# A change to a kernel

A Trainium2 kernel in Tile for eight cores. Each change is traced through the code before it is run; then its result is given, and at the end why.

## The inputs

From the reference program:

~~~python
D_MODEL = 2048
BATCH = 1
SEQ = 512
DEPTH = 1
CTX_LEN = 256
GRID_W = 64
D_MIX = D_MODEL
W_CONV = D_MIX // 2
W_LRU = D_MIX - W_CONV
N_CONV_GROUPS = 16
N_LRU_HEADS = 16
LRU_HEAD_DIM = W_LRU // N_LRU_HEADS
CONV_A_WIDTH = 3
CONV_A_LEFT = 1
CONV_B_WIDTH = 4
CONV_B_LEFT = 2
LRU_C = 8.0
N_DIR = 2
D_IN_PROJ = 4 * W_CONV + 2 * W_LRU
EPS = 1e-6
kernel_name = "hybrid_conv_rglru_parallel_heads_dit"
_drawn_inputs = setup_float32
def setup_float32(seed: int = 0) -> dict:
    key = jax.random.key(0)
    ks = jax.random.split(key, 20)
    f = jnp.float32
    nrm = lambda k, s, sc: jax.random.normal(k, s, f) * sc
    a0 = jax.random.uniform(ks[17], (DEPTH, N_DIR, W_LRU), f, 0.9, 0.999)
    s = a0 ** (1.0 / LRU_C)
    lru_lambda = jnp.log(s) - jnp.log1p(-s)
    return {
        "x": nrm(ks[0], (BATCH, SEQ, D_MODEL), 1.0),
        "c": nrm(ks[1], (BATCH, D_MODEL), 1.0),
        "ctx": nrm(ks[2], (BATCH, CTX_LEN, D_MODEL), 1.0),
        "c_ctx": nrm(ks[3], (D_MODEL,), 1.0),
        "norm_g": 1.0 + nrm(ks[4], (DEPTH, D_MODEL), 0.02),
        "w_ada": nrm(ks[5], (DEPTH, D_MODEL, 3 * D_MODEL), 0.5 * D_MODEL ** -0.5),
        "b_ada": nrm(ks[6], (DEPTH, 3 * D_MODEL), 0.02),
        "w_in": nrm(ks[7], (DEPTH, D_MODEL, D_IN_PROJ), D_MODEL ** -0.5),
        "w_conv_a": nrm(ks[8], (DEPTH, CONV_A_WIDTH, W_CONV), CONV_A_WIDTH ** -0.5),
        "w_conv_b": nrm(ks[9], (DEPTH, CONV_B_WIDTH, W_LRU), CONV_B_WIDTH ** -0.5),
        "b_conv_b": nrm(ks[10], (DEPTH, W_LRU), 0.02),
        "lru_wa": nrm(ks[11], (DEPTH, N_DIR, N_LRU_HEADS, LRU_HEAD_DIM, LRU_HEAD_DIM), LRU_HEAD_DIM ** -0.5),
        "lru_ba": nrm(ks[12], (DEPTH, N_DIR, W_LRU), 0.02),
        "lru_wx": nrm(ks[13], (DEPTH, N_DIR, N_LRU_HEADS, LRU_HEAD_DIM, LRU_HEAD_DIM), LRU_HEAD_DIM ** -0.5),
        "lru_bx": nrm(ks[14], (DEPTH, N_DIR, W_LRU), 0.02),
        "lru_lambda": lru_lambda,
        "w_out": nrm(ks[15], (DEPTH, D_MIX, D_MODEL), D_MIX ** -0.5),
        "final_g": 1.0 + nrm(ks[16], (D_MODEL,), 0.02),
    }
def setup_float32(seed=0):
    import zlib
    import numpy as np
    out = dict(_drawn_inputs(seed))
    spreads = {}
    factors = {'norm_g': 5.216,
     'lru_ba': 200.0,
     'lru_bx': 200.0,
     'final_g': 22.976,
     'ctx': 48.584,
     'c_ctx': 64.0,
     'b_conv_b': 64.0,
     'lru_lambda': 24.328,
     'w_conv_b': 7.345,
     'lru_wa': 8.0,
     'lru_wx': 8.0}
    for name, (base, spread) in spreads.items():
        noise = np.random.default_rng([zlib.crc32(name.encode()), seed]).standard_normal(out[name].shape)
        drawn = base * np.exp(spread * noise) if base else spread * noise
        out[name] = __import__('jax').numpy.asarray(drawn.astype(out[name].dtype))
    for name, factor in factors.items():
        out[name] = (out[name] * factor).astype(out[name].dtype)
    return out
def setup_inputs():
    return {k: jnp.asarray(v).astype(jnp.bfloat16) for k, v in setup_float32(0).items()}
~~~

## The kernel

This version passes the check below. Lines that stand in the diff are not repeated here, as marked.

~~~python
import concourse.bass as bass
from concourse import mybir
from concourse.libnrt import CoreAddress, get_dma_mask_from_physical, logical_to_physical_core_id
from concourse.masks import make_identity
from concourse.replica_groups import get_cc_xor_peer_info
BF = mybir.dt.bfloat16
F32 = mybir.dt.float32
ACT = mybir.ActivationFunctionType
ALU = mybir.AluOpType
ALL = ("core_a", "core_b", "hbm")
COLS = ("hbm", "core_a", "core_b")
GROUPS = [list(range(8))]
EPS = 1e-6
POOL = [mybir.EngineType.Pool]
def input_shard_spec():
    return {
        "x": (None, None, "hbm"),
        "ctx": (None, None, "hbm"),
        "norm_g": (None, COLS),
        "w_in": (None, "hbm", None),
        "w_conv_a": (None, None, ALL),
        "w_conv_b": (None, None, ALL),
        "b_conv_b": (None, ALL),
        "lru_wa": (None, None, ALL, None, None),
        "lru_wx": (None, None, ALL, None, None),
        "lru_ba": (None, None, ALL),
        "lru_bx": (None, None, ALL),
        "lru_lambda": (None, None, ALL),
        "w_out": (None, None, COLS),
        "final_g": (COLS,),
    }
def physical(arm, rank):
    return logical_to_physical_core_id(arm.logical - arm.logical % 8 + rank, arm.node_id_4)
def kernel(tc, ins, outs):
    nc = tc.nc
    out = outs[0]
    with (
        tc.sbuf_pool(name="sb", bufs=1) as sb,
        tc.psum_pool(name="ps", bufs=1) as ps,
        tc.manual_schedule(),
    ):
        V, A, G, T = nc.vector, nc.scalar, nc.gpsimd, nc.tensor
        dma = nc.sync.dma_start
        def after(inst, other):
            tc.add_manual_dep(
                inst.ins, other.ins.name, mybir.DependencyInfo(mybir.DependencyClass.Sync, mybir.DependencyReason.DATA), reason="pace the loads"
            )
            return inst
        xt = [sb.tile([128, 1024], BF, name=f"xt{i}") for i in range(6)]
        crow = sb.tile([128, 2, 16], BF, name="crow")
        def xload(i):
            src = ins["x"][0, 128 * i : 128 * i + 128, :] if i < 4 else ins["ctx"][0, 128 * i - 512 : 128 * i - 384, :]
            return dma(out=xt[i][:], in_=src)
        wssf = sb.tile([128, 16, 2, 129], F32, name="wss")
        wss = wssf[:].bitcast(BF)
        rfinf = wssf[:].rearrange("p k s c -> p (k s) c")
        rfin = rfinf.bitcast(BF)
        rss = sb.tile([128, 6], F32, name="rss")
        allS = sb.tile([128, 8, 4], F32, name="allS")
        allH = sb.tile([128, 8, 4], F32, name="allH")
        rv_ = {s: sb.tile([128, 512], BF, name=f"rv{s}") for s in range(6)}
        rvc = sb.tile([128, 256], BF, name="rvc")
# ... lines 63 to 78 stand in the diff
        pidT = T.partition_id()
        own = (pidT % 2) * 128
        oth = 128 - own
        colT = (pidT // 2) * 256
        pidV = V.partition_id()
        halfV = pidV % 2
        colV = halfV * 8 + (pidV // 2) * 2
        with tc.collective(
            replica_groups=GROUPS,
# ... lines 88 to 99 stand in the diff
                    cc.remote_dma(dst, src, remote_sem=cc.sems[sem], pid=peer.peer_pid, routing_id=peer.peer_routing_id, dma_engine_mask=peer.peer_dma_mask)
                cc.wait_inc(cc.sems[sem], 16, acquire=[dst])
            def allgather(dst, src, sem):
                inc = cc.remote_dma_broadcast_einops(dst, src, remote_sem=cc.sems[sem], repeat="R p f -> S p R f")
# ... lines 104 to 113 stand in the diff
            vc = sb.tile([128, 259], BF, name="vc")
            G.memset(vl[:], 0.0)
            G.memset(vc[:], 0.0)
            onesp = sb.tile([128, 67], F32, name="onesp")
            G.memset(onesp[:], 0.0)
            G.memset(onesp[:, 2:66], 1.0)
# ... lines 120 to 139 stand in the diff
            warm = bank("warm", "A")
            def spin(n):
                for _ in range(n):
                    T.matmul(warm[:], ident[:], xt[0][:, 0:512], start=True, stop=True)
# ... lines 144 to 191 stand in the diff
            half = lambda t: t[:].rearrange("p (j h) f -> p j h f", h=2)[:, :, bass.ds(halfV, 1), :].rearrange("p j h f -> p j (h f)")
            V.tensor_copy(sown[:], half(allS))
            sq3 = sumsq(3)
            pair_send(rss[:, 0:4], ss[:, 0:4], 0)
            scl = lambda t, k, v: t[:, k // 2, (k % 2) * 2 + v : (k % 2) * 2 + v + 1]
            hT = sb.tile([128, 8, 512], BF, name="hT")
            hT2 = sb.tile([128, 8, 512], BF, name="hT2")
            hTc = sb.tile([128, 8, 256], BF, name="hTc")
            for k in range(8):
                if k % 4 < 2:
# ... lines 202 to 210 stand in the diff
                p = bank(f"p{s}")
                pmm(p, s, off, hT2 if x is None else x, 0, 512, last, **kw)
                return p
# ... lines 214 to 352 stand in the diff
            qs = sb.tile([128, 512], BF, name="qs")
            av = [sb.tile([128, 768], F32, name=f"av{d}") for d in range(2)]
            tau = [sb.tile([128, 768], F32, name=f"tau{d}") for d in range(2)]
            st = [sb.tile([128, 768], BF, name=f"st{d}") for d in range(2)]
            bv = [sb.tile([128, 768], BF, name=f"bv{d}") for d in range(2)]
            ix = [sb.tile([128, 768], BF, name=f"ix{d}") for d in range(2)]
            hv = [sb.tile([128, 768], BF, name=f"hv{d}") for d in range(2)]
            def gates(lat, d):
                lo_x, n = (256, 512) if lat else (0, 256)
                for w in range(2):
                    pg = bank("pg", "A")
# ... lines 364 to 442 stand in the diff
            bg = sb.tile([128, 512], BF, name="bg")
            for t in range(2):
                puo = bank("puo")
                pmm(puo, 2, own, hT2, 256 * t, 256, last=False)
                fold(puo, rv_[2][:, hs(t)], 256)
                pbo = bank("pbo")
                pmm(pbo, 0, own, hT2, 256 * t, 256, last=False)
                fold(pbo, rv_[0][:, hs(t)], 256)
                ct = cu[:, 4 * t : 4 * t + 4, :]
                V.tensor_tensor(ct[:, :, 1:65], r4(puo[:, 0:256]), r4(cs[:, hs(t)]), op=ALU.mult)
                pz = bank("pz")
                for j in range(3):
                    T.matmul(r4(pz[:, 0:256]), dga[:, j, :], ct[:, :, j : j + 64], start=(j == 0), stop=(j == 2))
                V.tensor_mul(bg[:, hs(t)], pbo[:, 0:256], gs[:, hs(t)])
                V.tensor_mul(ya[t][:], pz[:, 0:256], bg[:, hs(t)])
                allgather(yall[0][:, :, hs(t)], ya[t][:], 13 + t)
            osbf = sb.tile([128, 4, 129], F32, name="osb")
            osb = osbf[:].bitcast(BF)
            sqo = sb.tile([128, 256], BF, name="sqo")
            po = [ps.tile([128, 256], F32, name=f"po{i}", tag="A", bufs=4) for i in range(4)]
            def out_b(i):
                T.matmul(po[i][:], ident[:], xt[i][:, bass.ds(colT, 256)], start=True, stop=False)
                for r in range(8):
                    T.matmul(po[i][:], yall[1][:, r, 128 * i : 128 * i + 128], wout[:, 8 + r, :], start=False, stop=False)
            def out_a(i):
                for r in range(8):
                    T.matmul(po[i][:], yall[0][:, r, 128 * i : 128 * i + 128], wout[:, r, :], start=False, stop=(r == 7))
            tot = sb.tile([128, 4], F32, name="tot")
            fin = [sb.tile([128, 8, 256], BF, name=f"fin{i}", tag=f"win{(4, 5, 3, 1)[i]}") for i in range(4)]
            def ship(i):
                A.activation(sqo[:], po[i][:], ACT.Square, accum_out=osbf[:, i, 128:129])
                V.tensor_mul(osb[:, i, 0:256], po[i][:], fgb[:])
                for arm in tc.SwitchCoreId(POOL, n=128):
                    me = arm.logical % 8
                    dst = physical(arm, 0)
                    addr = CoreAddress.from_physical(dst)
                    slot = (me % 2) * 4 + me // 2
                    cc.remote_dma(
                        rfinf[:, 8 * i + slot, :],
                        osbf[:, i, :],
                        remote_sem=cc.sems[15 + i],
                        pid=addr.pnc,
                        routing_id=addr.rid,
                        dma_engine_mask=get_dma_mask_from_physical(physical(arm, me), dst),
                    )
                    if me == 0:
                        total = sum(bin(get_dma_mask_from_physical(physical(arm, r), dst)).count("1") for r in range(8))
                        cc.wait_inc(cc.sems[15 + i], total, acquire=[rfinf[:, 8 * i : 8 * i + 8, :]])
            def finish(i, between=None):
                V.tensor_reduce(
                    tot[:, i : i + 1], rfinf[:, 8 * i : 8 * i + 8, 128:129].rearrange("p a b -> p (a b)"), axis=mybir.AxisListType.X, op=ALU.add
                )
                A.activation(tot[:, i : i + 1], tot[:, i : i + 1], ACT.Sqrt, scale=1.0 / 2048, bias=eps[:])
                if between is not None:
                    ship(between)
                V.reciprocal(tot[:, i : i + 1], tot[:, i : i + 1])
                for e in range(2):
                    V.tensor_scalar_mul(fin[i][:, 4 * e : 4 * e + 4, :], rfin[:, 8 * i + 4 * e : 8 * i + 4 * e + 4, 0:256], tot[:, i : i + 1])
                    dma(out=out[0, 128 * i : 128 * i + 128, 1024 * e : 1024 * e + 1024], in_=fin[i][:, 4 * e : 4 * e + 4, :].rearrange("p a b -> p (a b)"))
            out_b(0)
            out_b(1)
            out_a(0)
            ship(0)
            out_a(1)
            ship(1)
            out_b(2)
            out_a(2)
            finish(0, 2)
            out_b(3)
            out_a(3)
            finish(1, 3)
            finish(2)
            finish(3)
~~~

## The check

Each version is built for the chip and then run in the instruction-level simulator with its race detector on. The run must end, and the outputs must be finite and agree with the reference within bounds. A version can fail by a data race, a semaphore race, a deadlock, NaN or inf, wrong values, a read of memory that it has not written, or a refusal by the build. The simulator fills memory that was never written with NaN and refuses most reads of bytes that still belong to an earlier tile. Tile gives a tile its slot at its first write; tiles of one tag take their slots in the order in which the code first writes them, while other ready work may be reordered; a deadlock over slots is found when the kernel is built. The race detector takes semaphore waits and drains, with what follows from them, as order. Queue order serves between TensorE's matmuls and transposes, except in the row-tile case below; on another engine it does not order a compute instruction's write after an earlier compute instruction's read, whatever the distance. It also counts as data races, when nothing orders them, two engines on one PSUM bank and 32-partition quadrant, reads included; two matmuls from different row tiles of one tiling mode into one bank and quadrant; and two Pool instructions in which different Q7 cores both read or both write the same 16 partitions, the cores being counted from each operand's start partition. A wait on an engine's compute instruction covers its earlier compute instructions. Most reads of SBUF or PSUM bytes last written under another tensor's name are refused, padding included.

## Change 1, to the kernel above

~~~diff
--- before.py
+++ after.py
@@ -63,16 +63,21 @@
         rbias = sb.tile([128, 2], F32, name="rbias")
         yall = [sb.tile([128, 8, 512], BF, name="yall0"), sb.tile([128, 8, 512], BF, name="yall1")]
         G.memset(wssf[:, :, :, 128:129], 0.0)
+        prow = sb.tile([52, 128], BF, name="prow")
         xload(0)
         dma(out=crow[:, 0, :], in_=ins["c"][0, :].rearrange("(p k) -> p k", k=16))
-        xload(1)
+        dma(out=prow[2:50, :], in_=ins["b_ada"][0, :].rearrange("(j p) -> j p", p=128))
+        dma(out=prow[50:52, :], in_=ins["lru_lambda"][0])
+        dma(out=prow[0:2, :], in_=ins["norm_g"][0, :].rearrange("(j p) -> j p", p=128))
         dma(out=crow[:, 1, :], in_=ins["c_ctx"][:].rearrange("(p k) -> p k", k=16))
         adav = ins["w_ada"][0, :, :].rearrange("(p k) c -> p k c", k=16)
-        def adaload(eng, col, s, h):
-            return eng.dma_start(out=wss[:, 8 * h : 8 * h + 8, s, 0:256], in_=adav[:, 8 * h : 8 * h + 8, bass.ds(col + 2048 * s, 256)])
+        wgt = sb.tile([128, 16, 256], BF, name="wsc", tag="wgt")
         pidA = A.partition_id()
         colA = (pidA % 2) * 1024 + (pidA // 2) * 256
-        prow = sb.tile([50, 128], BF, name="prow")
+        for h in range(2):
+            A.dma_start(out=wgt[:, 8 * h : 8 * h + 8, :], in_=adav[:, 8 * h : 8 * h + 8, bass.ds(colA + 2048, 256)])
+        for i in range(1, 4):
+            xload(i)
         pid = nc.sync.partition_id()
         jS = pid // 2
         colS = (pid % 2) * 1024 + jS * 256
@@ -88,12 +93,7 @@
             shared_outs=[t[:] for t in (rss, allS, allH, rvc, rbias, *yall, *rv_.values(), wssf)],
             sems=20,
         ) as cc:
-            adaload(A, colA, 1, 0)
-            adaload(A, colA, 1, 1)
-            xload(2)
-            xload(3)
-            A.dma_start(out=prow[0:2, :], in_=ins["norm_g"][0, :].rearrange("(j p) -> j p", p=128))
-            A.dma_start(out=prow[2:50, :], in_=ins["b_ada"][0, :].rearrange("(j p) -> j p", p=128))
+            xload(4)
             def pair_send(dst, src, sem):
                 for arm in tc.SwitchCoreId(POOL, n=128):
                     peer = get_cc_xor_peer_info(arm.logical, 1, node_id_4=arm.node_id_4)
@@ -104,10 +104,12 @@
                 cc.wait_inc(cc.sems[sem], inc, acquire=[dst])
             ident = sb.tile([128, 128], BF, name="ident")
             make_identity(nc, ident[:])
+            ones = sb.tile([128, 128], BF, name="ones")
+            G.memset(ones[:], 1.0)
             eps = sb.tile([128, 1], F32, name="eps")
             G.memset(eps[:], EPS)
-            ones = sb.tile([128, 128], BF, name="ones")
-            G.memset(ones[:], 1.0)
+            mhalf = sb.tile([128, 6], F32, name="mhalf")
+            G.memset(mhalf[:], -0.5)
             wbd = sb.tile([128, 2, 2, 128], BF, name="wbd")
             G.memset(wbd[:], 0.0)
             vl = sb.tile([128, 8, 67], F32, name="vl")
@@ -120,20 +122,17 @@
             cu = sb.tile([128, 8, 66], BF, name="cu")
             G.memset(cu[:], 0.0)
             junk = sb.tile([128, 1], F32, name="junk")
-            mhalf = sb.tile([128, 6], F32, name="mhalf")
-            G.memset(mhalf[:], -0.5)
             sqa = sb.tile([128, 1024], BF, name="sqa")
             sqv = sb.tile([128, 1024], BF, name="sqv")
             ss = sb.tile([128, 6], F32, name="ss")
             rs = sb.tile([128, 6], F32, name="rs")
-            xh = [sb.tile([128, 1024], BF, name=f"xh{i}") for i in range(2)]
             def sumsq(i):
                 if i % 2 == 0:
                     return A.activation(sqa[:], xt[i][:], ACT.Square, accum_out=ss[:, i : i + 1])
                 return V.scalar_tensor_tensor(sqv[:], xt[i][:], 1.0, xt[i][:], op0=ALU.mult, op1=ALU.mult, accum_out=ss[:, i : i + 1])
             def rstd(lo, hi):
-                G.tensor_tensor(rs[:, lo:hi], ss[:, lo:hi], rss[:, lo:hi], op=ALU.add)
-                G.tensor_scalar(rs[:, lo:hi], rs[:, lo:hi], 1.0 / 2048, EPS, op0=ALU.mult, op1=ALU.add)
+                V.tensor_add(rs[:, lo:hi], ss[:, lo:hi], rss[:, lo:hi])
+                V.tensor_scalar(rs[:, lo:hi], rs[:, lo:hi], 1.0 / 2048, EPS, op0=ALU.mult, op1=ALU.add)
                 G.tensor_tensor(rs[:, lo:hi], rs[:, lo:hi], mhalf[:, lo:hi], op=ALU.pow)
             def bank(name, tag="B"):
                 return ps.tile([128, 512], F32, name=name, tag=tag, bufs=4)
@@ -144,48 +143,57 @@
             th = sb.tile([128, 2, 16], F32, name="th")
             sc2 = sb.tile([128, 16, 2], BF, name="sc2")
             ch = sb.tile([128, 2, 16], F32, name="ch")
-            A.activation(junk[:], eps[:], ACT.Tanh)
-            sumsq(0)
-            A.activation(th[:], crow[:], ACT.Tanh, scale=0.5)
-            V.tensor_scalar(ch[:], crow[:], 0.5, None, op0=ALU.mult)
-            sumsq(1)
-            for v in range(2):
-                V.scalar_tensor_tensor(sc2[:, :, v], th[:, v, :], 1.0, ch[:, v, :], op0=ALU.add, op1=ALU.mult)
+            prm = sb.tile([128, 4], F32, name="prm")
+            bad = sb.tile([128, 3, 2], F32, name="bad")
+            b1 = sb.tile([128, 2], F32, name="b1")
+            sp = sb.tile([128, 2], F32, name="sp")
+            m4 = sb.tile([128, 2], F32, name="m4")
+            p2 = sb.tile([128, 2], F32, name="p2")
+            ppr = ps.tile([128, 52], BF, name="ppr", tag="B", bufs=4)
+            tpk = [ps.tile([128, 2, 512], BF, name=f"tpk{m}", tag="A", bufs=4) for m in range(3)]
             win = [sb.tile([128, 8, 256], BF, name=f"win{s}", tag=f"win{s}") for s in range(6)]
             wv = ins["w_in"][0, :, :].rearrange("(k p) c -> p k c", p=128)
             def winload(s, k0=0, k1=8):
                 return dma(out=win[s][:, k0:k1, :], in_=wv[:, k0:k1, bass.ds(jS * 256 + 1024 * s, 256)])
-            tpk = [ps.tile([128, 2, 512], BF, name=f"tpk{m}", tag="A", bufs=4) for m in range(4)]
+            ms = sb.tile([128, 2, 2], F32, name="ms")
+            msh = sb.tile([128, 2, 2], F32, name="msh")
+            def ada(w, pa):
+                for j in range(2):
+                    for k in range(16):
+                        last = T.matmul(pa[:, j, :], w[:, k, 128 * j : 128 * j + 128], sc2[:, k, :], start=(k == 0), stop=(k == 15))
+                return last
+            spin(2)
+            T.transpose(ppr[:], prow[:], ident[0:52, 0:52])
+            spin(9)
+            A.activation(junk[:], eps[:], ACT.Softplus)
+            V.tensor_scalar(ch[:], crow[:], 0.5, None, op0=ALU.mult)
+            V.tensor_copy(prm[:, 0:2], ppr[:, 0:2])
+            V.tensor_copy(prm[:, 2:4], ppr[:, 50:52])
+            V.tensor_copy(bad[:], ppr[:, 2:50].rearrange("p (s q) -> p s q", s=3)[:, :, bass.ds(colV, 2)])
+            V.tensor_scalar_add(b1[:], bad[:, 1, :], 1.0)
+            A.activation(sp[:], prm[:, 2:4], ACT.Softplus, scale=-1.0)
+            A.activation(th[:], crow[:], ACT.Tanh, scale=0.5)
+            V.tensor_scalar_mul(m4[:], sp[:], -4.0)
+            V.tensor_scalar_mul(p2[:], sp[:], 2.0)
+            for v in range(2):
+                V.scalar_tensor_tensor(sc2[:, :, v], th[:, v, :], 1.0, ch[:, v, :], op0=ALU.add, op1=ALU.mult)
+            sumsq(0)
+            pa = ps.tile([128, 2, 2], F32, name="pas", tag="B", bufs=4)
+            lastpa = ada(wgt, pa)
+            spin(3)
+            tpk.append(ps.tile([128, 2, 512], BF, name="tpk3", tag="A", bufs=4))
             def xtrans(i):
                 for k in range(8):
                     T.transpose(tpk[k // 2][:, k % 2, 128 * i : 128 * i + 128], xt[i][:, 128 * k : 128 * k + 128], ident[:])
-            ms = sb.tile([128, 2, 2], F32, name="ms")
-            msh = sb.tile([128, 2, 2], F32, name="msh")
-            def ada(s, pa):
-                for j in range(2):
-                    for k in range(16):
-                        last = T.matmul(pa[j][:], wss[:, k, s, 128 * j : 128 * j + 128], sc2[:, k, :], start=(k == 0), stop=(k == 15))
-                return last
-            ppr = ps.tile([128, 50], BF, name="ppr", tag="B", bufs=4)
-            pa = [ps.tile([128, 2], F32, name=f"pas{j}", tag="B", bufs=4) for j in range(2)]
-            spin(14)
-            xtrans(0)
-            xtrans(1)
-            T.transpose(ppr[:], prow[:], ident[0:50, 0:50])
-            lastpa = ada(1, pa)
-            prm = sb.tile([128, 2], F32, name="prm")
-            bad = sb.tile([128, 3, 2], F32, name="bad")
-            b1 = sb.tile([128, 2], F32, name="b1")
-            V.tensor_copy(prm[:], ppr[:, 0:2])
-            V.tensor_copy(bad[:], ppr[:, 2:50].rearrange("p (s q) -> p s q", s=3)[:, :, bass.ds(colV, 2)])
-            V.tensor_scalar_add(b1[:], bad[:, 1, :], 1.0)
             for j in range(2):
-                V.tensor_scalar(ms[:, j, :], pa[j][:], b1[:, j : j + 1], prm[:, j : j + 1], op0=ALU.add, op1=ALU.mult)
+                V.tensor_scalar(ms[:, j, :], pa[:, j, :], b1[:, j : j + 1], prm[:, j : j + 1], op0=ALU.add, op1=ALU.mult)
             allgather(allS[:], ms[:].rearrange("p a b -> p (a b)"), 10)
             after(winload(4, 0, 4), lastpa)
             winload(4, 4, 8)
-            xtrans(2)
-            xtrans(3)
+            xload(5)
+            for i in range(4):
+                xtrans(i)
+            sumsq(1)
             sumsq(2)
             sown = sb.tile([128, 4, 4], F32, name="sown")
             shown = sb.tile([128, 4, 4], F32, name="shown")
@@ -202,9 +210,9 @@
                     V.tensor_scalar_mul(hT[:, k, :], tpk[k // 2][:, k % 2, :], scl(sown, k, 0))
                 else:
                     A.activation(hT[:, k, :], tpk[k // 2][:, k % 2, :], ACT.Identity, scale=scl(sown, k, 0))
-            def pmm(p, s, off, x, lo, n, last=True, ks=(0, 1, 2, 3, 4, 5, 6, 7)):
+            def pmm(p, s, off, x, lo, n, last=True, ks=(0, 1, 2, 3, 4, 5, 6, 7), first=True):
                 for k in ks:
-                    T.matmul(p[:, 0:n], win[s][:, k, bass.ds(off, 128)], x[:, k, lo : lo + n], start=(k == ks[0]), stop=(k == ks[-1] and last))
+                    T.matmul(p[:, 0:n], win[s][:, k, bass.ds(off, 128)], x[:, k, lo : lo + n], start=(first and k == ks[0]), stop=(k == ks[-1] and last))
             def fold(p, src, n=512):
                 T.matmul(p[:, 0:n], ident[:], src, start=False, stop=True)
             def proj(s, off, x=None, last=True, **kw):
@@ -214,139 +222,149 @@
             sn = {s: sb.tile([128, 512], BF, name=f"sn{s}") for s in range(6)}
             snc = sb.tile([128, 256], BF, name="snc")
             r8 = lambda ap: ap.rearrange("p (a b) -> p a b", a=8)
-            after(winload(5), sq3)
-            xload(4)
-            xload(5)
-            prow2 = sb.tile([14, 128], BF, name="prow2")
+            after(dma(out=wss[:, 0:8, 0, 0:256], in_=adav[:, 0:8, bass.ds(colS, 256)]), sq3)
+            dma(out=wss[:, 8:16, 0, 0:256], in_=adav[:, 8:16, bass.ds(colS, 256)])
+            prow2 = sb.tile([12, 128], BF, name="prow2")
             dma(out=prow2[0:2, :], in_=ins["lru_ba"][0])
             dma(out=prow2[2:4, :], in_=ins["lru_bx"][0])
-            dma(out=prow2[4:6, :], in_=ins["lru_lambda"][0])
-            dma(out=prow2[6:9, :], in_=ins["w_conv_a"][0])
-            dma(out=prow2[9:13, :], in_=ins["w_conv_b"][0])
-            dma(out=prow2[13:14, :], in_=ins["b_conv_b"][:, :])
-            early = (2, 3, 0, 1, 6, 7, 4, 5)
-            pvp = proj(4, oth, hT, ks=early)
-            ev4 = A.activation(sn[4][:], pvp[:], ACT.Identity)
-            rstd(0, 4)
-            dR = sb.tile([128, 4, 128], BF, name="dR")
-            for i in range(4):
-                G.tensor_scalar(dR[:, i, :], ident[:], rs[:, i : i + 1], None, op0=ALU.mult)
-            pair_send(rv_[4][:], sn[4][:], 2)
-            after(adaload(nc.sync, colS, 0, 0), ev4)
-            adaload(nc.sync, colS, 0, 1)
+            dma(out=prow2[4:7, :], in_=ins["w_conv_a"][0])
+            dma(out=prow2[7:11, :], in_=ins["w_conv_b"][0])
+            dma(out=prow2[11:12, :], in_=ins["b_conv_b"][:, :])
+            winload(5)
             for h in range(2):
                 for w, nm in enumerate(("lru_wa", "lru_wx")):
                     dma(out=wbd[64 * h : 64 * h + 64, :, w, 64 * h : 64 * h + 64], in_=ins[nm][0, :, h].rearrange("d i j -> i d j"))
-            winload(3)
-            pvo = proj(4, own, hT, last=False)
-            pR = bank("pR", "A")
-            T.matmul(pR[:], ones[:], dR[:].rearrange("p a b -> p (a b)"), start=True, stop=True)
-            Rb = sb.tile([128, 512], BF, name="Rb")
-            A.activation(Rb[:], pR[:], ACT.Identity)
+            spin(4)
+            pvp = proj(4, oth, hT, ks=(2, 3, 0, 1, 6, 7, 4, 5))
+            rstd(0, 4)
             sumsq(4)
-            for k in range(4):
-                V.tensor_mul(hT2[:, k, :], hT[:, k, :], Rb[:])
-            for k in range(4, 8):
-                G.tensor_mul(hT2[:, k, :], hT[:, k, :], Rb[:])
-            pqp = proj(5, oth, hT)
-            fold(pvo, rv_[4][:])
-            ppr2 = ps.tile([128, 14], BF, name="ppr2", tag="A", bufs=4)
-            T.transpose(ppr2[:], prow2[:], ident[0:14, 0:14])
-            prq = sb.tile([128, 14], F32, name="prq")
-            V.tensor_copy(prq[:], ppr2[:])
-            sp = sb.tile([128, 2], F32, name="sp")
-            A.activation(sp[:], prq[:, 4:6], ACT.Softplus, scale=-1.0)
-            A.activation(junk[:], sp[:, 0:1], ACT.Tanh)
             sumsq(5)
+            ev4 = A.activation(sn[4][:], pvp[:], ACT.Identity)
+            pair_send(rv_[4][:], sn[4][:], 2)
             pair_send(rss[:, 4:6], ss[:, 4:6], 1)
-            A.activation(sn[5][:], pqp[:], ACT.Identity)
-            pair_send(rv_[5][:], sn[5][:], 3)
-            pqo = proj(5, own, hT)
-            pah = [ps.tile([128, 2], F32, name=f"pah{j}", tag="A", bufs=4) for j in range(2)]
-            ada(0, pah)
-            hb = sb.tile([128, 4], F32, name="hb")
-            wb = lambda j: prq[:, 9 + j : 10 + j]
-            acl = sb.tile([128, 8, 64], F32, name="acl")
-            def tap(j):
-                V.scalar_tensor_tensor(acl[:], vl[:, :, j : j + 64], wb(j), acl[:], op0=ALU.mult, op1=ALU.add)
-            V.tensor_tensor(vl[:, :, 2:66], r8(pvo[:]), r8(Rb[:]), op=ALU.mult)
-            V.tensor_scalar_mul(hb[:], prq[:, 0:4], 0.5)
-            V.tensor_scalar(acl[:], vl[:, :, 0:64], wb(0), prq[:, 13:14], op0=ALU.mult, op1=ALU.add)
-            for j in range(2):
-                lastmod = V.tensor_scalar(msh[:, j, :], pah[j][:], bad[:, 0, j : j + 1], None, op0=ALU.add)
-            allgather(allH[:], msh[:].rearrange("p a b -> p (a b)"), 11)
-            after(winload(1), lastmod)
-            rstd(4, 6)
-            tap(1)
-            for i in range(2):
-                V.tensor_scalar_mul(xh[i][:], xt[4 + i][:], rs[:, 4 + i : 5 + i])
-            V.tensor_copy(shown[:], half(allH))
-            shb = sb.tile([128, 8], BF, name="shb")
-            V.tensor_copy(shb[:].rearrange("p (a b) -> p a b", a=4), shown[:, :, 0::2])
-            pbias = ps.tile([128, 2, 2], F32, name="pbias", tag="A", bufs=4)
-            for m in range(2):
-                for g, s in ((0, 4), (1, 5)):
-                    for k in range(8):
-                        T.matmul(pbias[:, m, g : g + 1], win[s][:, k, 128 * m : 128 * m + 128], shb[:, k : k + 1], start=(k == 0), stop=(k == 7))
-            bsb = sb.tile([128, 2, 2], F32, name="bsb")
-            def shift(k):
-                if k in (4, 5):
-                    A.activation(hT2[:, k, :], hT2[:, k, :], ACT.Identity, bias=scl(shown, k, 0))
-                else:
-                    (G if k == 7 else V).tensor_scalar(hT2[:, k, :], hT2[:, k, :], scl(shown, k, 0), None, op0=ALU.add)
-            for k in (4, 5, 0, 1):
-                shift(k)
-            V.tensor_copy(bsb[:, 1, :], pbias[:, bass.ds(1 - halfV, 1), :].rearrange("p a b -> p (a b)"))
-            bcp = V.tensor_copy(bsb[:, 0, :], pbias[:, bass.ds(halfV, 1), :].rearrange("p a b -> p (a b)"))
-            pair_send(rbias[:], bsb[:, 1, :], 4)
-            for k in (7, 2, 3, 6):
-                shift(k)
-            wgt = sb.tile([128, 16, 256], BF, name="wgt")
-            after(dma(out=wgt[:], in_=adav[:, :, bass.ds(colS + 4096, 256)]), bcp)
+            dR = sb.tile([128, 6, 128], BF, name="dR")
+            for i in range(4):
+                V.tensor_scalar_mul(dR[:, i, :], ident[:], rs[:, i : i + 1])
             tpc = [ps.tile([128, 4, 256], BF, name=f"tpc{m}", tag="A", bufs=4) for m in range(2)]
             for i in range(2):
                 for k in range(8):
-                    T.transpose(tpc[k // 4][:, k % 4, 128 * i : 128 * i + 128], xh[i][:, 128 * k : 128 * k + 128], ident[:])
-            tap(2)
-            pgp = proj(3, oth, ks=(0, 4, 1, 2, 5, 3, 6, 7))
+                    T.transpose(tpc[k // 4][:, k % 4, 128 * i : 128 * i + 128], xt[4 + i][:, 128 * k : 128 * k + 128], ident[:])
+            pvo = bank("pvo")
+            pmm(pvo, 4, own, hT, 0, 512, last=False, ks=(0, 1, 2, 3))
+            pR = bank("pR", "A")
+            T.matmul(pR[:], ones[:], dR[:, 0:4, :].rearrange("p a b -> p (a b)"), start=True, stop=True)
+            pmm(pvo, 4, own, hT, 0, 512, last=False, ks=(4, 5, 6, 7), first=False)
             for k in range(4):
-                V.tensor_scalar(hTc[:, k, :], tpc[0][:, k, :], scl(sown, k, 1), scl(shown, k, 1), op0=ALU.mult, op1=ALU.add)
-                A.activation(hTc[:, 4 + k, :], tpc[1][:, k, :], ACT.Identity, scale=scl(sown, 4 + k, 1), bias=scl(shown, 4 + k, 1))
-            tap(3)
-            evg = A.activation(sn[3][:], pgp[:], ACT.Identity)
-            pair_send(rv_[3][:], sn[3][:], 6)
+                V.tensor_scalar_mul(hTc[:, k, :], tpc[0][:, k, :], scl(sown, k, 1))
+                A.activation(hTc[:, 4 + k, :], tpc[1][:, k, :], ACT.Identity, scale=scl(sown, 4 + k, 1))
+            Rb = sb.tile([128, 768], BF, name="Rb")
+            A.activation(Rb[:, 0:512], pR[:], ACT.Identity)
+            rstd(4, 6)
+            for k in range(3):
+                V.tensor_mul(hT2[:, k, :], hT[:, k, :], Rb[:, 0:512])
+            ppr2 = ps.tile([128, 12], BF, name="ppr2", tag="A", bufs=4)
+            T.transpose(ppr2[:], prow2[:], ident[0:12, 0:12])
+            pah = ps.tile([128, 2, 2], F32, name="pah", tag="A", bufs=4)
+            ada(wss[:, :, 0, :], pah)
+            for j in range(2):
+                lastmod = V.tensor_scalar(msh[:, j, :], pah[:, j, :], bad[:, 0, j : j + 1], None, op0=ALU.add)
+            allgather(allH[:], msh[:].rearrange("p a b -> p (a b)"), 11)
+            fold(pvo, rv_[4][:])
+            for i in (4, 5):
+                V.tensor_scalar_mul(dR[:, i, :], ident[:], rs[:, i : i + 1])
+            prq = sb.tile([128, 12], F32, name="prq")
+            V.tensor_copy(prq[:], ppr2[:])
+            pRc = bank("pRc", "A")
+            T.matmul(pRc[:, 0:256], ones[:], dR[:, 4:6, :].rearrange("p a b -> p (a b)"), start=True, stop=True)
+            A.activation(Rb[:, 512:768], pRc[:, 0:256], ACT.Identity)
             pcx = bank("pcx", "A")
             pmm(pcx, 4, oth, hTc, 0, 256)
             A.activation(snc[:], pcx[:, 0:256], ACT.Identity)
             pair_send(rvc[:], snc[:], 5)
+            for k in (6, 7):
+                G.tensor_mul(hT2[:, k, :], hT[:, k, :], Rb[:, 0:512])
             pcv = bank("pcv", "A")
             pmm(pcv, 4, own, hTc, 0, 256)
+            hb = sb.tile([128, 4], F32, name="hb")
+            wah = sb.tile([128, 3], F32, name="wah")
+            wb = lambda j: prq[:, 7 + j : 8 + j]
+            bcv = prq[:, 11:12]
+            acl = sb.tile([128, 8, 64], F32, name="acl")
+            def tap(j):
+                V.scalar_tensor_tensor(acl[:], vl[:, :, j : j + 64], wb(j), acl[:], op0=ALU.mult, op1=ALU.add)
+            for k in (3, 4, 5):
+                V.tensor_mul(hT2[:, k, :], hT[:, k, :], Rb[:, 0:512])
+            V.tensor_tensor(vl[:, :, 2:66], r8(pvo[:]), r8(Rb[:, 0:512]), op=ALU.mult)
+            V.tensor_copy(shown[:], half(allH))
+            shb = sb.tile([128, 8, 2], BF, name="shb")
+            V.tensor_copy(shb[:].rearrange("p a v -> p (a v)"), shown[:].rearrange("p a b -> p (a b)"))
+            def shift(k):
+                if k >= 4:
+                    A.activation(hT2[:, k, :], hT2[:, k, :], ACT.Identity, bias=scl(shown, k, 0))
+                else:
+                    V.tensor_scalar(hT2[:, k, :], hT2[:, k, :], scl(shown, k, 0), None, op0=ALU.add)
+            pbias = ps.tile([128, 2, 2], F32, name="pbias", tag="A", bufs=4)
+            for m in range(2):
+                for k in range(8):
+                    T.matmul(pbias[:, m, :], win[4][:, k, 128 * m : 128 * m + 128], shb[:, k, :], start=(k == 0), stop=(k == 7))
+            bsb = sb.tile([128, 2, 2], F32, name="bsb")
+            for k in (0, 4, 1, 5, 2, 6, 3, 7):
+                shift(k)
+                if k == 1:
+                    V.tensor_copy(bsb[:, 1, :], pbias[:, bass.ds(1 - halfV, 1), :].rearrange("p a b -> p (a b)"))
+                    bcp = V.tensor_copy(bsb[:, 0, :], pbias[:, bass.ds(halfV, 1), :].rearrange("p a b -> p (a b)"))
+            pair_send(rbias[:], bsb[:, 1, :], 4)
+            after(winload(3), bcp)
+            winload(1)
+            wgt = sb.tile([128, 16, 256], BF, name="wgt", tag="wgt")
+            dma(out=wgt[:], in_=adav[:, :, bass.ds(colS + 4096, 256)])
+            winload(2)
+            wout = sb.tile([128, 16, 256], BF, name="wout")
+            wov = ins["w_out"][0, :, :].rearrange("(q p) c -> p q c", p=128)
+            dma(out=wout[:, 8:16, :], in_=wov[:, 8:16, :])
+            winload(0)
+            dma(out=wout[:, 0:8, :], in_=wov[:, 0:8, :])
+            fgb = sb.tile([128, 256], BF, name="fgb")
+            dma(out=fgb[:], in_=ins["final_g"][:].partition_broadcast(128))
             wt = sb.tile([128, 64], F32, name="wt")
             wtj = sb.tile([128, 64], F32, name="wtj")
+            wtc = sb.tile([128, 256], F32, name="wtc")
             dgb = sb.tile([128, 4, 128], BF, name="dgb")
             dga = sb.tile([128, 3, 128], BF, name="dga")
-            wah = sb.tile([128, 3], F32, name="wah")
             G.tensor_scalar(wt[:], onesp[:, 0:64], wb(0), None, op0=ALU.mult)
             for j in range(1, 4):
                 G.tensor_scalar(wtj[:], onesp[:, j : j + 64], wb(j), None, op0=ALU.mult)
                 G.tensor_add(wt[:], wt[:], wtj[:])
             for j in range(4):
-                G.tensor_scalar(dgb[:, j, :], ident[:], wb(j), None, op0=ALU.mult)
-            G.tensor_scalar(wah[:], prq[:, 6:9], 0.5, None, op0=ALU.mult)
-            for j in range(3):
-                G.tensor_scalar(dga[:, j, :], ident[:], wah[:, j : j + 1], None, op0=ALU.mult)
-            m4 = sb.tile([128, 2], F32, name="m4")
-            p2 = sb.tile([128, 2], F32, name="p2")
-            V.tensor_scalar_mul(m4[:], sp[:], -4.0)
-            V.tensor_scalar_mul(p2[:], sp[:], 2.0)
+                A.activation(dgb[:, j, :], ident[:], ACT.Identity, scale=wb(j))
+            G.tensor_scalar(wah[:], prq[:, 4:7], 0.5, None, op0=ALU.mult)
+            pqp = proj(5, oth, ks=(0, 4, 1, 5, 2, 6, 3, 7))
+            A.activation(sn[5][:], pqp[:], ACT.Identity)
+            pair_send(rv_[5][:], sn[5][:], 3)
+            vcf = sb.tile([128, 256], F32, name="vcf")
+            V.tensor_add(vcf[:], pcv[:, 0:256], rvc[:])
+            V.tensor_mul(vc[:, 2:258], vcf[:], Rb[:, 512:768])
+            pcc = bank("pcc", "A")
+            for j in range(4):
+                T.matmul(pcc[:, 0:256], dgb[:, j, :], vc[:, j : j + 256], start=(j == 0), stop=(j == 3))
+            V.tensor_scalar_mul(hb[:], prq[:, 0:4], 0.5)
+            V.tensor_scalar(acl[:], vl[:, :, 0:64], wb(0), bcv, op0=ALU.mult, op1=ALU.add)
+            tap(1)
             btot = sb.tile([128, 2], F32, name="btot")
-            hbq = sb.tile([128, 1], F32, name="hbq")
             xb = sb.tile([128, 1024], BF, name="xb")
             V.tensor_add(btot[:], bsb[:, 0, :], rbias[:])
+            V.tensor_copy(wtc[:], wt[:, 32:33].broadcast_to([128, 256]))
+            V.tensor_copy(wtc[:, 0:32], wt[:, 0:32])
+            V.tensor_copy(wtc[:, 224:256], wt[:, 32:64])
+            V.tensor_scalar(wtc[:], wtc[:], btot[:, 1:2], bcv, op0=ALU.mult, op1=ALU.add)
+            V.tensor_add(xb[:, 0:256], wtc[:], pcc[:, 0:256])
+            A.activation(xb[:, 768:1024], xb[:, 0:256], ACT.Identity)
+            tap(2)
+            tap(3)
             V.scalar_tensor_tensor(
                 r8(xb[:, 256:768]), wt[:].unsqueeze(1).broadcast_to([128, 8, 64]), btot[:, 0:1], acl[:], op0=ALU.mult, op1=ALU.add
             )
-            V.tensor_scalar_mul(hbq[:], btot[:, 1:2], 0.5)
+            pqo = proj(5, own)
             tg = [[sb.tile([128, 768], F32, name=f"tg{d}{w}") for w in range(2)] for d in range(2)]
             qn = sb.tile([128, 512], F32, name="qn")
             tq = sb.tile([128, 512], F32, name="tq")
@@ -364,79 +382,77 @@
                     T.matmul(pg[:, 0:n], wbd[:, d, w, :], xb[:, lo_x : lo_x + n], start=True, stop=True)
                     lo = (256 if d == 0 else 0) if lat else (0 if d == 0 else 512)
                     A.activation(tg[d][w][:, lo : lo + n], pg[:, 0:n], ACT.Tanh, scale=0.5, bias=hb[:, 2 * w + d : 2 * w + d + 1])
-            V.tensor_add(vc[:, 2:258], pcv[:, 0:256], rvc[:])
-            after(winload(2), evg)
+            def decay(d):
+                A.activation(av[d][:], tg[d][0][:], ACT.Exp, scale=m4[:, d : d + 1], bias=m4[:, d : d + 1])
+                A.activation(tau[d][:], tg[d][0][:], ACT.Tanh, scale=p2[:, d : d + 1], bias=p2[:, d : d + 1])
+                V.scalar_tensor_tensor(ix[d][:], tg[d][1][:], 1.0, xb[:, 256 * d : 256 * d + 768], op0=ALU.add, op1=ALU.mult)
+            gates(False, 0)
             gates(True, 0)
+            V.tensor_add(qn[:], pqo[:], rv_[5][:])
+            pgp = bank("pgp")
+            pmm(pgp, 3, oth, hT2, 0, 512, last=False, ks=(0, 1, 2, 3))
+            decay(0)
+            gates(False, 1)
             gates(True, 1)
+            pmm(pgp, 3, oth, hT2, 0, 512, ks=(4, 5, 6, 7), first=False)
+            V.tensor_copy(sn[3][:], pgp[:])
+            pair_send(rv_[3][:], sn[3][:], 6)
+            decay(1)
+            A.activation(tq[:], qn[:], ACT.Tanh, scale=0.5)
             pgo = proj(3, own)
-            pcc = bank("pcc", "A")
-            for j in range(4):
-                T.matmul(pcc[:, 0:256], dgb[:, j, :], vc[:, j : j + 256], start=(j == 0), stop=(j == 3))
-            V.tensor_scalar(xb[:, 0:256], pcc[:, 0:256], prq[:, 13:14], None, op0=ALU.add)
-            V.tensor_copy(xb[:, 768:1024], xb[:, 0:256])
-            V.tensor_add(qn[:], pqo[:], rv_[5][:])
-            V.tensor_mul(qn[:], qn[:], Rb[:])
+            pcp = proj(1, oth)
+            V.scalar_tensor_tensor(qs[:], tq[:], 1.0, qn[:], op0=ALU.add, op1=ALU.mult)
             pgc = ps.tile([128, 2], F32, name="pgc", tag="A", bufs=4)
             for j in range(2):
                 for k in range(16):
                     T.matmul(pgc[:, j : j + 1], wgt[:, k, 128 * j : 128 * j + 128], sc2[:, k, 0:1], start=(k == 0), stop=(k == 15))
-            gates(False, 0)
-            gates(False, 1)
-            wout = sb.tile([128, 16, 256], BF, name="wout")
-            wov = ins["w_out"][0, :, :].rearrange("(q p) c -> p q c", p=128)
-            dma(out=wout[:, 8:16, :], in_=wov[:, 8:16, :])
-            pcp = proj(1, oth)
             gcol = sb.tile([128, 2], F32, name="gcol")
             dg = sb.tile([128, 2, 128], BF, name="dg")
             gtb = sb.tile([128, 256], BF, name="gtb")
             gf = sb.tile([128, 512], F32, name="gf")
             tgg = sb.tile([128, 512], F32, name="tgg")
             gs = sb.tile([128, 512], F32, name="gs")
+            V.tensor_add(gf[:], pgo[:], rv_[3][:])
+            A.activation(tgg[:], gf[:], ACT.Tanh, scale=0.5)
+            V.tensor_copy(sn[1][:], pcp[:])
+            pair_send(rv_[1][:], sn[1][:], 7)
             V.tensor_add(gcol[:], pgc[:], bad[:, 2, :])
             for j in range(2):
                 V.tensor_scalar_mul(dg[:, j, :], ident[:], gcol[:, j : j + 1])
-            V.tensor_add(gf[:], pgo[:], rv_[3][:])
-            A.activation(tq[:], qn[:], ACT.Tanh, scale=0.5, bias=hbq[:])
             for d in range(2):
-                V.scalar_tensor_tensor(ix[d][:], tg[d][1][:], 1.0, xb[:, 256 * d : 256 * d + 768], op0=ALU.add, op1=ALU.mult)
+                A.activation(st[d][:], tau[d][:], ACT.Sqrt, scale=0.0625)
+            pco_ = bank("pco_")
+            pmm(pco_, 1, own, hT2, 0, 512, ks=(0, 1, 2, 3), last=False)
             pgr = ps.tile([128, 256], F32, name="pgr", tag="A", bufs=4)
             T.matmul(pgr[:], ones[:], dg[:].rearrange("p a b -> p (a b)"), start=True, stop=True)
-            A.activation(sn[1][:], pcp[:], ACT.Identity)
-            pair_send(rv_[1][:], sn[1][:], 7)
-            for d in range(2):
-                A.activation(av[d][:], tg[d][0][:], ACT.Exp, scale=m4[:, d : d + 1], bias=m4[:, d : d + 1])
-                A.activation(tau[d][:], tg[d][0][:], ACT.Tanh, scale=p2[:, d : d + 1], bias=p2[:, d : d + 1])
+            pmm(pco_, 1, own, hT2, 0, 512, ks=(4, 5, 6, 7), first=False)
             A.activation(gtb[:], pgr[:], ACT.Identity)
-            A.activation(tgg[:], gf[:], ACT.Tanh, scale=0.5)
-            G.tensor_scalar(tq[:], tq[:], 1.0, None, op0=ALU.add)
-            pco_ = proj(1, own)
-            winload(0)
-            dma(out=wout[:, 0:8, :], in_=wov[:, 0:8, :])
-            fgb = sb.tile([128, 256], BF, name="fgb")
-            dma(out=fgb[:], in_=ins["final_g"][:].partition_broadcast(128))
+            for j in range(3):
+                G.tensor_scalar(dga[:, j, :], ident[:], wah[:, j : j + 1], None, op0=ALU.mult)
             cs = sb.tile([128, 512], BF, name="cs")
-            V.scalar_tensor_tensor(qs[:], qn[:], btot[:, 1:2], tq[:], op0=ALU.add, op1=ALU.mult)
-            V.tensor_add(cs[:], pco_[:], rv_[1][:])
-            V.scalar_tensor_tensor(gs[:], tgg[:], 1.0, gf[:], op0=ALU.add, op1=ALU.mult)
-            pup = proj(2, oth)
-            A.activation(sn[2][:], pup[:], ACT.Identity)
-            pair_send(rv_[2][:], sn[2][:], 8)
-            for d in range(2):
-                A.activation(st[d][:], tau[d][:], ACT.Sqrt, scale=0.0625)
-            for d in range(2):
+            def scan(d):
                 V.tensor_mul(ix[d][:], ix[d][:], st[d][:])
                 V.scalar_tensor_tensor(bv[d][:], av[d][:], 1.0, ix[d][:], op0=ALU.add, op1=ALU.mult)
                 o = slice(None) if d == 0 else slice(None, None, -1)
                 V.tensor_tensor_scan(hv[d][:, o], av[d][:, o], bv[d][:, o], 0.0, op0=ALU.mult, op1=ALU.add)
+            scan(0)
+            pup = proj(2, oth)
+            A.activation(sn[2][:], pup[:], ACT.Identity)
+            pair_send(rv_[2][:], sn[2][:], 8)
+            scan(1)
+            yb = sb.tile([128, 512], BF, name="yb")
+            V.tensor_add(yb[:], hv[0][:, 256:768], hv[1][:, 0:512])
+            V.tensor_mul(yb[:], yb[:], qs[:])
             pbp = proj(0, oth)
             A.activation(sn[0][:], pbp[:], ACT.Identity)
             pair_send(rv_[0][:], sn[0][:], 9)
-            yb = sb.tile([128, 512], BF, name="yb")
-            V.tensor_add(yb[:], hv[0][:, 256:768], hv[1][:, 0:512])
-            V.tensor_mul(yb[:], yb[:], qs[:])
+            for q in range(8, 16):
+                G.tensor_mul(wout[:, q, :], wout[:, q, :], gtb[:])
             allgather(yall[1][:], yb[:], 12)
-            for q in (*range(8, 16), *range(8)):
+            for q in range(8):
                 G.tensor_mul(wout[:, q, :], wout[:, q, :], gtb[:])
+            V.scalar_tensor_tensor(gs[:], tgg[:], 1.0, gf[:], op0=ALU.add, op1=ALU.mult)
+            V.tensor_add(cs[:], pco_[:], rv_[1][:])
             hs = lambda t: slice(256 * t, 256 * t + 256)
             r4 = lambda ap: ap.rearrange("p (a b) -> p a b", a=4)
             ya = [sb.tile([128, 256], BF, name=f"ya{t}") for t in range(2)]
~~~

### Trace

1. Hunks in order.
- Loads: `prow` grows to 52 rows; a new tile `wsc` with tag `wgt` takes the scale columns of `w_ada`; x loads move before the collective.
- Collective start: the `wss` half `s=1` loads vanish.
- Constants: `mhalf` moves, `xh` goes, and `rstd` moves two operations to Vector.
- Prologue: `spin(2)`, `spin(9)`, `spin(3)`; one `pa` tile; `tpk` is made as three tiles plus an appended fourth (PSUM tag A).
- `pmm` gains `first`.
- Middle: `spin(4)`, a split `pvo`, transposes straight from `xt[4]` and `xt[5]`, six-block `dR`, `Rb` of 768, two-column `pbias`, and the new `wtc` and `vcf`.
- Tail: projections 5, 3 and 1 move, gates and decay are regrouped, and the scans are split.

2. `prow`. Rows 0:2 hold `norm_g` (256 per core), rows 2:50 hold `b_ada` (6144/128 = 48), and rows 50:52 hold `lru_lambda`. All 52 rows are written before `T.transpose(ppr[:], prow[:], ident[0:52, 0:52])`. `prm[:, 0:2]` and `prm[:, 2:4]` take the matching columns, and `sp` reads 2:4. This closes.

3. `wsc` and the later `wgt` share one slot. The first is read only by `ada(wgt, pa)`, where the name still means `wsc`. The second is written by a load issued after `after(winload(3), bcp)`, and `bcp` depends on later TensorE work than that `ada`. No reader of the first tile follows. Closed.

4. Does anything still read `wss` half `s=1` unwritten? `ada(wss[:, :, 0, :], pah)` reads k = 0..15, columns 0:256 of s=0, and both halves of k are loaded. `finish(i)` reads slots 8i..8i+7, which the eight remote sends fill in full (129 words). Nothing else reads s=1.

5. Accumulation in a shared bank. In `pa`, the j=0 group runs k=0..15 to its end, then j=1 starts in the same bank. The Trainium skill's page on PSUM says the first-matmul flag clears bits and not data, so the finished j=0 values stay. `pah` and `pbias` (m=0, then m=1) are likewise sequential. For `pvo`, k=0 starts, k=4 has `first=False`, and `fold` adds with `start=False`; `pR` is in another bank. `pgp` and `pco_` have the same shape.

6. Values of the context path. `hTc` now carries only the scale `scl(sown, k, 1)`. The row norm comes back in `V.tensor_mul(vc[:, 2:258], vcf[:], Rb[:, 512:768])`. The shift comes back as `btot[:, 1:2]` times the tap sums `wtc`. For position 0, `wt[0]` counts only taps over ones; positions 32..223 use `wt[32]`, all four taps; 224..255 use `wt[32:64]`, whose last entry drops the right tap. These agree with zero padding of 2 left and 1 right. `shb` flattens to 2k+v, as does `shown`: pair k//2, entry (k%2)*2+v. Correct.

7. Values of projection 5. It now runs on `hT2` after every `shift(k)`, so `Rb` and the shift are already in it; the old multiply and `hbq` are gone with reason. `tq` loses its add of 1, and `qs` puts it back with `op0=ALU.add`.

8. Pool order. `rstd(0, 4)` precedes `pair_send(rv_[4]...)`; `rstd(4, 6)` follows semaphore 1's wait; allH, rvc, the two `hT2` products, rbias, then rv5. Each send's data needs only earlier Pool results: for instance `snc` needs `pcx`, behind `pRc`, behind `rs[:, 4:6]`. No cross-core cycle appears.

9. Gates. Context d=0 writes tg 0:256 and latent 256:768; d=1 writes 512:768 and 0:512. Both precede their `decay(d)`, so 768 columns are written.

10. Operands and space. `vcf` and the `xb` add each take one PSUM input. Pool takes none. `xh` frees 4 KiB, while `wtc`, `vcf`, `Rb` and `dR` add about 3 KiB.

11. PSUM tag A has four slots. First writes in code order: `warm` (`spin(2)`), then in `xtrans(0)` k=0 takes `tpk0`, k=2 `tpk1`, k=4 `tpk2`, and k=6 writes `tpk[3]`, the fifth tile. Which slot is free then? `warm` is released after its last access. In the old code that was `spin(14)`, ahead of `xtrans(0)`. Now `spin(4)`, just before `pvp`, still runs `T.matmul(warm[:], ...)`. So `warm` is held past the point where `tpk3` needs a slot.

12. Can another slot free itself in written order? `tpk0` is released by `hT[:, 0, :]` and `hT[:, 1, :]`, which read columns from `xtrans(0)` to `xtrans(3)`. `xtrans(1)` to `xtrans(3)` sit behind the blocked k=6 transpose on TensorE, and `tpk1` and `tpk2` are the same. Thus TensorE waits for a slot that only later TensorE instructions release: a cycle. The later tile() call for `tpk3` changes nothing, since the slot is taken at the first write.

13. Could the builder lift `spin(4)` above that transpose? Its operands `ident` and `xt[0]` are ready, and so are the k<6 transposes, so free reordering would break the cycle. The kernel is under `tc.manual_schedule()`, and the spins are placed as pacing between phases, which fits an order kept as written. What that mode does with ready work is not printed, so this remains the uncertain point.

14. The remaining tag uses. `tpc0`, `tpc1`, `pR`, `ppr2` fill tag A, and `pah` follows once `pR`, `tpc0` or `tpc1` is read. `pRc`, `pcx`, `pcv`, `pbias`, `pcc` each find a tile released by reads that need no later TensorE work. In tag B, `pco_` is held until `cs`, beside only `pup` and `pbp`. No second cycle.

15. Weighing. The arithmetic, first writes, accumulation flags and cross-core order close. The one fault found is the fifth tag A tile against `spin(4)`; in written order it is certain and would be met at build. If the scheduler moves ready TensorE work forward, the version would pass, with the riskiest new access being the `wgt` slot reuse, closed by `after(winload(3), bcp)`. The forecast is a slot deadlock, with substantial doubt.

Verdict before the run: it deadlocks (chance of passing: 44 in 100).

### Result

The version deadlocked.

~~~text
concourse.bass_interp.DeadlockException: Deadlock detected!
Tile tpk3_259 (needed by I-273, InstMatmult from kernel.py::187) is waiting for a slot of tag 'A' of pool 'ps' (bufs=4); all of that tag's slots are held by tpk0_187, tpk1_188, tpk2_189, warm_176.
If the tiles on a line above must be live at the same time, raise bufs= for their tag or give some of them another tag.
Core 0, ins I-274, InstMatmult from kernel.py::187 deadlocked waiting for instruction I-273, InstMatmult from kernel.py::187 to start in instruction I-274
Core 0, ins I-275, InstMatmult from kernel.py::187 deadlocked waiting for instruction I-274, InstMatmult from kernel.py::187 to start in instruction I-275
Core 0, ins I-281, InstMatmult from kernel.py::187 deadlocked waiting for instruction I-273, InstMatmult from kernels/tile_own_a
~~~

## Trying a fix

Steps 11 and 12 already found the deadlock: tpk3_259, wanted by I-273, waits on tag 'A' held by tpk0_187, tpk1_188, tpk2_189 and warm_176, which spin(4) keeps. Separately, step 4 overlooks that only core 0 receives the sends: cores 1 to 7 read unwritten s=1 words in finish; zeros repair this.

~~~diff
--- before.py
+++ after.py
@@ -64,4 +64,5 @@
         yall = [sb.tile([128, 8, 512], BF, name="yall0"), sb.tile([128, 8, 512], BF, name="yall1")]
         G.memset(wssf[:, :, :, 128:129], 0.0)
+        G.memset(wssf[:, :, 1, 0:128], 0.0)
         prow = sb.tile([52, 128], BF, name="prow")
         xload(0)
@@ -137,5 +138,5 @@
             def bank(name, tag="B"):
                 return ps.tile([128, 512], F32, name=name, tag=tag, bufs=4)
-            warm = bank("warm", "A")
+            warm = bank("warm")
             def spin(n):
                 for _ in range(n):
~~~

Tag A then holds exactly tpk0 to tpk3. In tag B, warm, ppr, pas and pvp fill four slots, and pvo takes the one that ppr leaves after Vector's early copies, so no wait closes a cycle. The new memset covers the s=1 words beside column 128, uses no extra space, and precedes the collective as its neighbour does. The remaining doubt is a second fault in the rearranged middle that the build-time deadlock hid. Chance of passing: 80 in 100.

The patched version passed the check.

The run confirms that nothing else printed fails the check once both lines stand. It does not prove the memset on its own, since no run tested it alone, and the patched version was not run on a chip. The patch cures the slot cycle and keeps `spin(4)` and the reordering. It gives up a tag 'B' slot until `spin(4)` ends, and Pool fills 2048 more words per partition. On cores 1 to 7 no output rows arrive in either version, so the zeros there only give the read in `finish(i)` defined bytes; they supply no value of the result.

## Why change 1 failed

Tile gives a tile its slot at its first write, by the check's statement, and keeps it until the tile's last access; a fifth tile of a four-slot tag therefore needs one earlier tile whose last access does not lie behind it. Before the change the last use of `warm` was `spin(14)`, ahead of `xtrans(0)`, which protected the `tpk3` write.

For the memset the rule is the check's refusal of unwritten memory, on each core by itself; the old `adaload(A, colA, 1, ...)` calls had written those bytes.

On a chip. The build stops while the instructions are being ordered, so no program exists and nothing reaches a chip.

The trace in hindsight. The forecast was right, and steps 11 and 12 decided it.

Step 13's doubt, "free reordering would break the cycle", is settled for this build: the transposes were not passed over. Its reading of `tc.manual_schedule()` was a guess.

Step 4 is false where it says that the eight remote sends fill the slots that `finish(i)` reads. That holds on core 0 alone, since every arm sends to `physical(arm, 0)`, while `finish(i)` runs on all eight cores. `rfinf` is `wssf` viewed as 32 blocks, so slots 8i to 8i+7 are k = 4i to 4i+3 with both s values. On cores 1 to 7 the change leaves words 0 to 127 of the s=1 blocks unwritten, and the patched version fills them with `G.memset(wssf[:, :, 1, 0:128], 0.0)`. So step 15 is wrong that the first writes close and that the version would pass if ready work moved forward. The deadlock came first, so no run shows that read of unwritten memory.

Step 10's growth was left approximate: `wtc` 1024, `vcf` 1024, `Rb` 512 and `dR` 512 bytes per partition give exactly 3 KiB.

To carry over. When warm-up matmuls are added later in a TensorE sequence, find the last access of the PSUM tile they write. At each first write of a tile of its tag before that point, count it with the tiles of the tag that are still held: either a slot is free, or one of them must be released by work that does not wait behind that write.
